# A change to a kernel

A Trainium2 kernel in Tile. Each change is traced through the code before it is run; then its result is given, and at the end why.

## The inputs

From the reference program:

~~~python
D_MODEL = 1024
BATCH = 1
SEQ = 1024
DEPTH = 2
DEC_BATCH = 8
DEC_SEQ = 8
PAST_LEN = 8192
PAGE_SIZE = 128
N_MIXERS = 2
N_A = (DEPTH + 1) // 2
N_B = DEPTH // 2
CONV_A = 3
CONV_B = 31
D_FF = ((8 * D_MODEL // 3 + 255) // 256) * 256
PLE_DIM = 256
RMS_EPS = 1e-6
LN_EPS = 1e-5
kernel_name = "hybrid_shortconv_conformer_decoder_step"
_first_inputs = setup_inputs
_narrow_inputs = setup_inputs
_drawn_inputs = setup_inputs
def setup_inputs(seed: int = 0) -> dict:
    key = jax.random.key(seed)
    ks = iter(jax.random.split(key, 40))
    f32 = jnp.float32
    D = D_MODEL
    def nrm(shape, scale):
        return jax.random.normal(next(ks), shape, f32) * scale
    def gain(shape):
        return 1.0 + nrm(shape, 0.01)
    return {
        "x_prompt": nrm((BATCH, SEQ, D), 1.0),
        "x_sample": nrm((DEC_BATCH, DEC_SEQ, D), 1.0),
        "p_prompt": nrm((DEPTH, BATCH, SEQ, PLE_DIM), 1.0),
        "p_sample": nrm((DEPTH, DEC_BATCH, DEC_SEQ, PLE_DIM), 1.0),
        "state_conv_a": nrm((N_A, DEC_BATCH, CONV_A - 1, D), 1.0),
        "state_conv_b": nrm((N_B, DEC_BATCH, CONV_B - 1, D), 0.5),
        "g_mix": gain((DEPTH, D)),
        "g_ffn": gain((DEPTH, D)),
        "g_ple": gain((DEPTH, D)),
        "g_final": gain((D,)),
        "a_w_in": nrm((N_A, D, 3 * D), D ** -0.5),
        "a_conv": nrm((N_A, CONV_A, D), CONV_A ** -0.5),
        "a_w_out": nrm((N_A, D, D), D ** -0.5),
        "b_w_pw1": nrm((N_B, D, 2 * D), D ** -0.5),
        "b_b_pw1": nrm((N_B, 2 * D), 0.01),
        "b_conv": nrm((N_B, CONV_B, D), CONV_B ** -0.5),
        "b_b_conv": nrm((N_B, D), 0.01),
        "b_ln_g": gain((N_B, D)),
        "b_ln_b": nrm((N_B, D), 0.01),
        "b_w_pw2": nrm((N_B, D, D), D ** -0.5),
        "b_b_pw2": nrm((N_B, D), 0.01),
        "ffn_w_gu": nrm((DEPTH, D, 2 * D_FF), D ** -0.5),
        "ffn_w_down": nrm((DEPTH, D_FF, D), D_FF ** -0.5),
        "ple_w_gate": nrm((DEPTH, D, D), D ** -0.5),
        "ple_w_proj": nrm((DEPTH, PLE_DIM, D), PLE_DIM ** -0.5),
    }
def setup_inputs(seed=0):
    import zlib
    import numpy as np
    out = dict(_first_inputs(seed))
    spreads = {}
    factors = {}
    for name, (base, spread) in spreads.items():
        noise = np.random.default_rng([zlib.crc32(name.encode()), seed]).standard_normal(out[name].shape)
        drawn = base * np.exp(spread * noise) if base else spread * noise
        out[name] = __import__('jax').numpy.asarray(drawn.astype(out[name].dtype))
    for name, factor in factors.items():
        out[name] = (out[name] * factor).astype(out[name].dtype)
    return out
def setup_inputs(seed=0):
    out = dict(_narrow_inputs(seed))
    wider = {'g_mix': 3.67,
     'g_ffn': 8.83,
     'g_ple': 12.0,
     'g_final': 6.4,
     'b_b_pw1': 5.84,
     'b_b_conv': 8.81,
     'b_ln_g': 12.0,
     'b_ln_b': 12.0,
     'b_b_pw2': 11.21}
    for name, times in wider.items():
        mean = out[name].mean()
        out[name] = (mean + times * (out[name] - mean)).astype(out[name].dtype)
    return out
def setup_inputs(seed=0):
    import zlib
    import numpy as np
    out = dict(_drawn_inputs(seed))
    spreads = {}
    factors = {'g_ple': 2.738}
    for name, (base, spread) in spreads.items():
        noise = np.random.default_rng([zlib.crc32(name.encode()), seed]).standard_normal(out[name].shape)
        drawn = base * np.exp(spread * noise) if base else spread * noise
        out[name] = __import__('jax').numpy.asarray(drawn.astype(out[name].dtype))
    for name, factor in factors.items():
        out[name] = (out[name] * factor).astype(out[name].dtype)
    return out
~~~

## The kernel

This version passes the check below. Parts that the changes do not touch are left out, as marked.

~~~python
from collections import deque
from contextlib import ExitStack
import numpy as np
import concourse.bacc as bacc
import concourse.bass as bass
import concourse.tile as tile
from concourse import mybir
from concourse._compat import with_exitstack
from concourse._compat import with_exitstack
from concourse._compat import with_exitstack
from concourse.bass_utils import run_bass_kernel_spmd
F32 = mybir.dt.float32
# ... lines 13 to 15 left out
PSUM = bass.MemoryType.PSUM
P = 128
D = 1024
KD = D // P
DFF = 2816
KF = DFF // P
PLE = 256
KP = PLE // P
SEQ = 1024
NS = 8
LS = 8
T = SEQ + NS * LS
CA = 3
CB = 31
HALF = 512
# ... lines 31 to 36 stand in the diff
    ("g_mix", 2 * KD), ("g_ffn", 2 * KD), ("g_ple", 2 * KD), ("g_final", KD),
    ("a_conv", CA * KD), ("b_b_pw1", 2 * KD), ("b_conv", CB * KD), ("b_b_conv", KD),
    ("b_ln_g", KD), ("b_ln_b", KD), ("b_b_pw2", KD),
):
    _V[_name] = _nv
    _nv += _n
NV = _nv
LA = CA - 1
LB = CB - 1
UA0_COLS = LA + SEQ + NS * (LA + LS)
SMP_A = LA + SEQ
UA_COLS = LB + HALF
UB_COLS = LB + HALF + NS * (LB + LS)
# ... lines 50 to 59 stand in the diff
GJ = Group(0, T, [(0, 288), (288, 512), (800, 288)], 224, 1536)
GA = Group(0, HALF, [(0, HALF)], 0, 512)
GB = Group(HALF, TB, [(0, TB // 2), (TB // 2, TB // 2)], HALF - TB // 2, 1024)
def hidden_order(split):
    starts = np.cumsum([0] + split).tolist()
    ops = [("up", i) for i in range(split[0])]
    for b, n in enumerate(split):
        nxt = range(starts[b + 1], starts[b + 2]) if b + 1 < len(split) else range(0)
        if len(nxt):
            ops.append(("up", nxt[0]))
        ops.append(("down", b, starts[b], n))
        ops += [("up", i) for i in nxt[1:]]
    return ops
def ple_order():
    ops = [("gate", 0), ("gate", 1), ("proj", 0)]
    for j in range(2, KD):
        ops += [("gate", j), ("proj", j - 1)]
    return ops + [("proj", KD - 1)]
def smp(a):
    return a.rearrange("p (s c) -> p s c", s=NS)
class Net:
    RAW, RING = 2, 3
    def __init__(self, ctx, tc, xT, wall, pT, sa, sb, vecs, yT, sa_p, sa_s, sb_p, sb_s):
        self.ctx, self.tc, self.nc = ctx, tc, tc.nc
# ... lines 84 to 95 stand in the diff
            t = self.pw.tile([P, KD * P], F32, name="wraw", tag="wraw", bufs=self.RAW)
            self.nc.sync.dma_start(t, self.wall[self.order[self.n_raw]])
            self.raw[self.n_raw] = t
            self.n_raw += 1
    def prep_to(self, n):
        nc = self.nc
        while self.n_prep < min(n, len(self.order)):
            u = self.n_prep
            self.fetch_to(u + 1)
            raw = self.raw.pop(u)
            hi = self.pw.tile([P, KD * P], F32R, name="whi", tag="whi", bufs=self.RING)
            lo = self.pw.tile([P, KD * P], F32R, name="wlo", tag="wlo", bufs=self.RING)
            nc.scalar.activation(hi, raw, AF.Copy)
            nc.gpsimd.tensor_tensor(lo, raw, hi.bitcast(F32), ALU.subtract)
            self.hi[u], self.lo[u] = hi, lo
            self.n_prep += 1
# ... lines 112 to 152 stand in the diff
    def split(self, dst, src, scale=None):
        nc = self.nc
        nc.scalar.activation(dst[:, 0], src, AF.Copy, scale=1.0 if scale is None else scale)
        if scale is None:
            nc.vector.tensor_tensor(dst[:, 1], src, dst[:, 0].bitcast(F32), ALU.subtract)
        else:
            nc.vector.scalar_tensor_tensor(
                dst[:, 1], src, scale, dst[:, 0].bitcast(F32), ALU.mult, ALU.subtract)
    def tmp(self, g, name="t"):
        return self.pt.tile([P, self.TW], F32, name=name, tag="t")[:, :g.n]
# ... lines 163 to 169 stand in the diff
        nc = self.nc
        acc = self.sqacc[:, g.off:g.off + g.n]
        if j == 0:
            nc.scalar.activation(acc, self.hs(g, j), AF.Square)
        else:
            sq = self.tmp(g, "sq")
            nc.scalar.activation(sq, self.hs(g, j), AF.Square)
            nc.gpsimd.tensor_tensor(acc, acc, sq, ALU.add)
    def ones_mm(self, ps, src):
        self.nc.tensor.matmul(ps, self.ones, src, start=True, stop=True)
    def rsqrt(self, v, out, g):
        nc = self.nc
        e = self.tmp(g, "nt")
        nc.scalar.activation(out, v, AF.Abs_reciprocal_sqrt)
        nc.vector.tensor_tensor(e, out, out, ALU.mult)
# ... lines 185 to 206 stand in the diff
    def add_h(self, g, j, ps, bias=None):
        h = self.hs(g, j)
        if bias is None:
# ... lines 210 to 233 stand in the diff
            q = self.tmp(g)
            for k in reversed(range(CA)):
                for o, i in ((q[:, :SEQ], u[:, k:k + SEQ]), (smp(q[:, SEQ:]), usm[:, :, k:k + LS])):
                    if k == CA - 1:
                        nc.scalar.activation(o, i, AF.Copy, scale=w[:, k:k + 1])
# ... lines 239 to 252 stand in the diff
                continue
            _, b, k0, n = op
# ... lines 255 to 267 stand in the diff
            t = self.tmp(g)
            def gate(ps):
                nc.vector.tensor_tensor(t, ps, r, ALU.mult)
                nc.scalar.activation(t, t, AF.Silu)
                nc.gpsimd.tensor_tensor(t, t, r, ALU.mult)
                self.after(bg)
            psg = self.item(g, y)
            if f == 0:
                psu = self.item(g, y, mid=lambda: self.rms(g))
                gate(psg)
            else:
                gate(psg)
                psu = self.item(g, y)
            nc.vector.tensor_tensor(t, psu, t, ALU.mult)
            a = self.pX.tile([P, 2, self.TW], F32R, name="act", tag="X")[:, :, :g.n]
            nc.scalar.activation(a[:, 0], t, AF.Copy)
# ... lines 284 to 310 stand in the diff
                ps = self.item(g, y, mid=(lambda: self.rms(g)) if j == 1 else None)
                if j == 0:
# ... lines 313 to 335 stand in the diff
            if g is GA:
                u = self.ua[j] = self.pua.tile([P, UA_COLS], F32, name=f"ua{j}")
                ub = self.ub[j] = self.pub.tile([P, UB_COLS], F32, name=f"ub{j}")
                nc.gpsimd.memset(u[:, :LB], 0.0)
                nc.sync.dma_start(ub[:, SMP_B:], self.sb[j])
            else:
                u = ub = self.ub[j]
            t = self.tmp(g)
            def gate(ps):
                nc.vector.tensor_tensor(t, ps, r, ALU.mult)
                nc.scalar.activation(t, t, AF.Sigmoid, bias=self.vec("b_b_pw1", KD + j))
                self.after(bg)
            psg = self.item(g, y)
            if j == 0:
                psa = self.item(g, y, mid=lambda: self.rms(g))
                gate(psg)
            else:
                gate(psg)
                psa = self.item(g, y)
            q = self.tmp(g)
            nc.vector.tensor_tensor(q, psa, r, ALU.mult)
            ba = self.vec("b_b_pw1", j)
            nc.vector.scalar_tensor_tensor(
                u[:, LB:LB + HALF], q[:, :HALF], ba, t[:, :HALF], ALU.add, ALU.mult)
            if g is GA:
                nc.scalar.activation(ub[:, :LB], u[:, HALF:], AF.Copy)
            else:
                ubs = smp(ub[:, SMP_B:])
                nc.vector.scalar_tensor_tensor(
                    ubs[:, :, LB:], smp(q[:, HALF:]), ba, smp(t[:, HALF:]), ALU.add, ALU.mult)
# ... lines 366 to 388 stand in the diff
            nc.scalar.activation(pr, u[:, k:k + HALF], AF.Copy, scale=w[:, k:k + 1])
            if i == 0:
# ... lines 391 to 438 stand in the diff
        nc = self.nc
        z = self.z(g, j)
# ... lines 441 to 448 stand in the diff
            self.pe_later.append([2, mean])
            return
        sq = self.tmp(g, "sq")
# ... lines 452 to 468 stand in the diff
        nc.vector.tensor_tensor(z, z, self.rs, ALU.mult)
        nc.scalar.activation(
# ... lines 471 to 485 stand in the diff
            h, h, self.vec("g_final", j), self.rg(g), ALU.mult, ALU.mult)
        self.nc.sync.dma_start(self.yT[j][:, g.off:g.off + g.n], h)
    def run(self):
        nc, tc, ctx = self.nc, self.tc, self.ctx
        def pool(name, c=ctx, side="left", space=None, bufs=1):
            kw = {} if space is None else {"space": space}
            return c.enter_context(tc.tile_pool(name=name, bufs=bufs, side=side, reuse_waits="tile", **kw))
        cst = pool("const")
        self.v = cst.tile([P, NV], F32, name="vecs_sb")
        self.ones = cst.tile([P, P], F32, name="ones")
        ph = pool("h")
        self.pw = pool("w")
        pst = pool("stat")
        self.r = pst.tile([P, T], F32, name="r")
# ... lines 500 to 603 stand in the diff
    BG_FFN = 3.0
@with_exitstack
def net(ctx, tc, *args):
    with tc.manual_schedule():
        Net(ctx, tc, *args).run()
_INS = ["xT", "wall", "pT", "sa", "sb", "vecs"]
_OUTS = {
    "yT": (KD, P, T), "sa_p": (KD, P, LA), "sa_s": (KD, P, NS * LA),
    "sb_p": (KD, P, LB), "sb_s": (KD, P, NS * LB),
}
def _blocks(w):
    k, m = w.shape
    return w.reshape(k // P, P, m // P, P).transpose(0, 2, 1, 3)
def _layout(i):
    f = {k: np.asarray(v) for k, v in i.items()}
    units = []
    def hidden(ups, down, split):
        for op in hidden_order(split):
            if op[0] == "up":
                for w, m in ups:
                    units.append(w[:, m + op[1]])
            else:
                _, _, k0, n = op
                units.append(down[k0:k0 + n].transpose(1, 0, 2, 3).reshape(-1, P, P))
# ... lines 628 to 649 stand in the diff
        return np.ascontiguousarray(x.T).reshape(-1, P, T)
    def state(s, n):
        pad = np.concatenate([s, np.zeros((NS, LS, D), s.dtype)], 1)
        return np.ascontiguousarray(pad.transpose(2, 0, 1)).reshape(KD, P, NS * (n + LS))
    def cols(v):
        return v.reshape(-1, P).T
    def taps(w):
        return w.reshape(-1, KD, P).transpose(2, 1, 0).reshape(P, -1)
    vecs = np.concatenate([
        cols(f["g_mix"]), cols(f["g_ffn"]), cols(f["g_ple"]), cols(f["g_final"]),
        taps(f["a_conv"]), cols(f["b_b_pw1"]), taps(f["b_conv"]), cols(f["b_b_conv"]),
        cols(f["b_ln_g"]), cols(f["b_ln_b"]), cols(f["b_b_pw2"])], 1)
    return {
        "xT": tokens(f["x_prompt"], f["x_sample"]),
        "wall": wall,
        "pT": np.stack([tokens(f["p_prompt"][l], f["p_sample"][l]) for l in range(2)]),
        "sa": state(f["state_conv_a"][0], LA),
        "sb": state(f["state_conv_b"][0], LB),
        "vecs": vecs,
    }
def kernel(**inputs):
# ... lines 671 to 677 left out
    y = np.ascontiguousarray(r["yT"].reshape(D, T).T)
    def state(s, n):
        return np.ascontiguousarray(s.reshape(D, -1, n).transpose(1, 2, 0))[None]
# ... lines 681 to 684 left out
~~~

## The check

Each version is built for the chip and then run in the instruction-level simulator with its race detector on. The run must end, and the outputs must be finite and agree with the reference within bounds. A version can fail by a data race, a semaphore race, a deadlock, NaN or inf, wrong values, a read of memory that it has not written, or a refusal by the build. The simulator fills memory that was never written with NaN and refuses most reads of bytes that still belong to an earlier tile. Tile gives a tile its slot at its first write; tiles of one tag take their slots in the order in which the code first writes them, while other ready work may be reordered; a deadlock over slots is found when the kernel is built. The race detector takes semaphore waits and drains, with what follows from them, as order. Queue order serves between TensorE's matmuls and transposes, except in the row-tile case below; on another engine it does not order a compute instruction's write after an earlier compute instruction's read, whatever the distance. It also counts as data races, when nothing orders them, two engines on one PSUM bank and 32-partition quadrant, reads included; two matmuls from different row tiles of one tiling mode into one bank and quadrant; and two Pool instructions in which different Q7 cores both read or both write the same 16 partitions, the cores being counted from each operand's start partition. A wait on an engine's compute instruction covers its earlier compute instructions. Most reads of SBUF or PSUM bytes last written under another tensor's name are refused, padding included.

## Change 1, to the kernel above

~~~diff
--- before.py
+++ after.py
@@ -31,6 +31,8 @@
 TB = T - HALF
 RMS_EPS = 1e-6
 LN_EPS = 1e-5
+POOL_TAPS = 7
+HALF_TILE = 9.0
 _V = {}
 _nv = 0
 for _name, _n in (
@@ -50,10 +52,11 @@
 SMP_B = LB + HALF
 FFN_SPLIT = [3, 2, 2, 3, 3, 3, 3, 3]
 MIX_SPLIT = [2, 3, 3]
-N_UNITS_0 = 4 * KD + 3 * KF + KD + 2
+N_UNITS_0 = 4 * KD + 3 * KF
+N_PLE = KD + KP
 N_PW1 = 2 * KD
-N_UNITS_1 = KD + 3 * KF + KD + 2
-N_UNITS = N_UNITS_0 + N_PW1 + N_UNITS_1
+N_UNITS_1 = KD + 3 * KF + KD
+N_UNITS = N_UNITS_0 + N_PLE + N_PW1 + KP + N_UNITS_1
 class Group:
     def __init__(self, off, n, chunks, base, width):
         self.off, self.n, self.chunks, self.base, self.width = off, n, chunks, base, width
@@ -84,12 +87,16 @@
         self.xT, self.wall, self.pT, self.sa, self.sb, self.vecs = xT, wall, pT, sa, sb, vecs
         self.yT, self.sa_p, self.sa_s, self.sb_p, self.sb_s = yT, sa_p, sa_s, sb_p, sb_s
         first = list(range(N_UNITS_0))
-        pw1 = list(range(N_UNITS_0, N_UNITS_0 + N_PW1))
-        rest = list(range(N_UNITS_0 + N_PW1, N_UNITS))
-        self.order = first + pw1 + pw1 + rest + rest
+        middle = list(range(N_UNITS_0, N_UNITS_0 + N_PLE + N_PW1))
+        proj = list(range(middle[-1] + 1, N_UNITS - N_UNITS_1))
+        rest = list(range(N_UNITS - N_UNITS_1, N_UNITS))
+        self.order = first + 2 * middle + proj + 2 * rest
         self.raw, self.hi, self.lo = {}, {}, {}
         self.n_raw = self.n_prep = self.blk = 0
         self.bg = deque()
+        self.shift_late = True
+        self.lanes = [deque(), deque()]
+        self.lane_cost = [0.0, HALF_TILE]
         self.pe_later = []
     def fetch_to(self, n):
         while self.n_raw < min(n, len(self.order)):
@@ -112,41 +119,72 @@
             self.fetch_to(u + 1 + self.RAW)
             self.hi.pop(u - self.RING, None)
             self.lo.pop(u - self.RING, None)
-    def item(self, g, rhs, mid=None):
-        nc = self.nc
-        ps = self.pps.tile([P, g.width], F32, name="ps", tag="ps")
+    def block(self, g, ps, blk, x, first, last):
+        u, s = divmod(blk, KD)
+        whi = self.hi[u][:, s * P:(s + 1) * P]
+        wlo = self.lo[u][:, s * P:(s + 1) * P]
+        for i, (w, part) in enumerate(((whi, 0), (whi, 1), (wlo, 0))):
+            for c, n in g.chunks:
+                self.nc.tensor.matmul(
+                    ps[:, g.base + c:g.base + c + n], w, x[:, part, c:c + n],
+                    start=(first and i == 0), stop=(last and i == 2),
+                )
+    def psum(self, g):
+        return self.pps.tile([P, g.width], F32, name="ps", tag="ps")
+    def item(self, g, rhs, mid=None, at=4):
+        ps = self.psum(g)
         for k, x in enumerate(rhs):
-            u, s = divmod(self.blk, KD)
+            self.prep_to(self.blk // KD + self.RING)
+            self.block(g, ps, self.blk, x, k == 0, k == len(rhs) - 1)
             self.blk += 1
-            self.prep_to(u + self.RING)
-            whi = self.hi[u][:, s * P:(s + 1) * P]
-            wlo = self.lo[u][:, s * P:(s + 1) * P]
-            for w, part in ((whi, 0), (whi, 1), (wlo, 0)):
-                for c, n in g.chunks:
-                    nc.tensor.matmul(
-                        ps[:, g.base + c:g.base + c + n], w, x[:, part, c:c + n],
-                        start=(k == 0 and w is whi and part == 0),
-                        stop=(k == len(rhs) - 1 and w is wlo),
-                    )
-            if mid is not None and k == 0:
+            if mid is not None and k == at:
                 mid()
         return ps[:, g.base:g.base + g.n]
-    def after(self, budget=0.0):
+    def pair(self, g, rhs):
+        ps = [self.psum(g) for _ in range(2)]
+        self.prep_to(self.blk // KD + self.RING)
+        for k, x in enumerate(rhs):
+            for i in range(2):
+                self.block(g, ps[i], self.blk + i * len(rhs) + k, x, k == 0, k == len(rhs) - 1)
+        self.blk += 2 * len(rhs)
+        return [p[:, g.base:g.base + g.n] for p in ps]
+    def later(self):
         for e in list(self.pe_later):
             e[0] -= 1
             if e[0] <= 0:
                 self.pe_later.remove(e)
                 e[1]()
-        while budget > 0 and self.bg:
-            cost, fn = self.bg.popleft()
-            fn()
-            budget -= cost
+    def next_bg(self):
+        if self.bg:
+            return self.bg.popleft()
+        live = [i for i in range(2) if self.lanes[i]]
+        if not live:
+            return None
+        if len(live) == 1:
+            i = live[0]
+            self.lane_cost[1 - i] = max(self.lane_cost[1 - i], self.lane_cost[i] - HALF_TILE)
+        else:
+            i = 0 if self.lane_cost[0] <= self.lane_cost[1] else 1
+        step = self.lanes[i].popleft()
+        self.lane_cost[i] += step[0]
+        return step
+    def after(self, budget=0.0):
+        self.later()
+        while budget > 0:
+            step = self.next_bg()
+            if step is None:
+                break
+            step[1]()
+            budget -= step[0]
     def drain(self):
-        while self.bg or self.pe_later:
-            while self.pe_later:
-                self.pe_later.pop(0)[1]()
-            if self.bg:
-                self.bg.popleft()[1]()
+        while True:
+            step = self.next_bg()
+            if step is not None:
+                step[1]()
+            elif self.pe_later:
+                self.later()
+            else:
+                break
     def vec(self, name, j, n=1):
         c = _V[name] + j * n
         return self.v[:, c:c + n]
@@ -163,7 +201,10 @@
     def hs(self, g, j):
         return self.h[j][:, g.off:g.off + g.n]
     def norm_split(self, g, j, gain):
-        y = self.pY.tile([P, 2, self.TW], F32R, name="hn", tag="Y")[:, :, :g.n]
+        if self.pYA is not None and g is GA:
+            y = self.pYA.tile([P, 2, HALF], F32R, name="hna", tag="YA")
+        else:
+            y = self.pY.tile([P, 2, self.YW], F32R, name="hn", tag="Y")[:, :, :g.n]
         self.split(y, self.hs(g, j), gain)
         return y
     def norm_stat(self, g, j):
@@ -185,22 +226,24 @@
         nc.vector.tensor_tensor(e, e, v, ALU.mult)
         nc.vector.tensor_scalar(e, e, -0.5, 1.5, ALU.mult, ALU.add)
         nc.vector.tensor_tensor(out, out, e, ALU.mult)
-    def sum_p(self, g, src):
-        ps = self.pm.tile([P, 1024], F32, name="st", tag="st", bufs=1)
+    def sum_p(self, g, src, use):
         for c, n in g.chunks:
-            self.ones_mm(ps[:, g.base + c:g.base + c + n], src[:, c:c + n])
-        return ps[:, g.base:g.base + g.n]
+            ps = self.pps.tile([P, self.PSW], F32, name="ps", tag="ps")[:, :n]
+            self.ones_mm(ps, src[:, c:c + n])
+            use(ps, slice(c, c + n))
     def rms(self, g):
         nc = self.nc
         v = self.tmp(g, "nv")
         sq = self.sqacc[:, g.off:g.off + g.n]
+        def use(ps, c):
+            nc.vector.tensor_scalar(v[:, c], ps, 1.0 / D, RMS_EPS, ALU.mult, ALU.add)
         if g is GJ:
             for c, n, tag in ((0, 512, "m1"), (512, 512, "m2"), (1024, 64, "m1")):
                 ps = self.pps.tile([P, 512], F32, name="st", tag=tag, bufs=1)[:, :n]
                 self.ones_mm(ps, sq[:, c:c + n])
-                nc.vector.tensor_scalar(v[:, c:c + n], ps, 1.0 / D, RMS_EPS, ALU.mult, ALU.add)
+                use(ps, slice(c, c + n))
         else:
-            nc.vector.tensor_scalar(v, self.sum_p(g, sq), 1.0 / D, RMS_EPS, ALU.mult, ALU.add)
+            self.sum_p(g, sq, use)
         self.rsqrt(v, self.rg(g), g)
     def rg(self, g):
         return self.r[:, g.off:g.off + g.n]
@@ -210,24 +253,30 @@
             self.nc.vector.tensor_tensor(h, ps, h, ALU.add)
         else:
             self.nc.vector.scalar_tensor_tensor(h, ps, bias, h, ALU.add, ALU.add)
-    def mixer_a(self):
+    def mixer_a(self, y):
         nc = self.nc
         g = GJ
-        y = self.y
         r = self.rg(g)
+        self.r2 = self.pu0.tile([P, T], F32, name="r2", bufs=1)
         acts = {}
         def up(f):
-            u = self.pt.tile([P, UA0_COLS], F32, name="u0", tag="u0", bufs=2)
+            u = self.pu0.tile([P, UA0_COLS], F32, name="u0", tag="u0")
             nc.gpsimd.memset(u[:, 0:LA], 0.0)
             nc.sync.dma_start(u[:, SMP_A:], self.sa[f])
             usm = smp(u[:, SMP_A:])
-            psc = self.item(g, y)
-            psh = self.item(g, y, mid=(lambda: self.rms(g)) if f == 0 else None)
+            if f == 0:
+                psc, psh = self.pair(g, y)
+            else:
+                psc, psh = self.item(g, y), self.item(g, y)
             t = self.tmp(g)
-            nc.vector.tensor_tensor(t, psc, r, ALU.mult)
-            nc.gpsimd.tensor_tensor(t, t, r, ALU.mult)
+            nc.scalar.activation(t, psc, AF.Copy)
             nc.vector.tensor_tensor(u[:, LA:LA + SEQ], psh[:, :SEQ], t[:, :SEQ], ALU.mult)
             nc.vector.tensor_tensor(usm[:, :, LA:], smp(psh[:, SEQ:]), smp(t[:, SEQ:]), ALU.mult)
+            if f == 0:
+                psb = self.item(g, y, mid=lambda: self.rms(g), at=0)
+                nc.vector.tensor_tensor(self.r2, r, r, ALU.mult)
+            for o, i in ((u[:, LA:LA + SEQ], self.r2[:, :SEQ]), (usm[:, :, LA:], smp(self.r2[:, SEQ:]))):
+                nc.gpsimd.tensor_tensor(o, o, i, ALU.mult)
             nc.sync.dma_start(self.sa_p[f], u[:, SEQ:SEQ + LA])
             nc.sync.dma_start(smp(self.sa_s[f]), usm[:, :, LS:])
             w = self.vec("a_conv", f, CA)
@@ -239,14 +288,16 @@
                     else:
                         nc.vector.scalar_tensor_tensor(o, i, w[:, k:k + 1], o, ALU.mult, ALU.add)
             nc.gpsimd.tensor_tensor(q, q, r, ALU.mult)
-            psb = self.item(g, y)
+            if f:
+                psb = self.item(g, y)
             nc.vector.tensor_tensor(q, psb, q, ALU.mult)
             a = self.pX.tile([P, 2, T], F32R, name="act", tag="X")
             self.split(a, q)
             acts[f] = a
-        self.hidden(g, MIX_SPLIT, up, acts, 0, "g_ffn", 0)
-    def hidden(self, g, split, up, acts, layer, gain, bg):
-        self_y = []
+        return self.hidden(g, MIX_SPLIT, up, acts, 0, "g_ffn")
+    def hidden(self, g, split, up, acts, layer, gain, bg=0.0, swap=lambda: None, groups=None):
+        groups = groups or [g]
+        out = {q: [] for q in groups}
         for op in hidden_order(split):
             if op[0] == "up":
                 up(op[1])
@@ -255,13 +306,15 @@
             for j in range(KD):
                 self.add_h(g, j, self.item(g, [acts[k0 + i] for i in range(n)]))
                 if b == len(split) - 1:
-                    self_y.append(self.norm_split(g, j, self.vec(gain, layer * KD + j)))
+                    if j == 0:
+                        swap()
+                    for q in groups:
+                        out[q].append(self.norm_split(q, j, self.vec(gain, layer * KD + j)))
                     self.norm_stat(g, j)
                 self.after(bg * n / KD)
-        self.y = self_y
-    def ffn(self, g, layer, bg=0.0):
-        nc = self.nc
-        y = self.y
+        return [out[q] for q in groups]
+    def ffn(self, g, layer, y, bg=0.0, **kw):
+        nc = self.nc
         r = self.rg(g)
         acts = {}
         def up(f):
@@ -284,27 +337,31 @@
             nc.vector.tensor_tensor(a[:, 1], t, a[:, 0].bitcast(F32), ALU.subtract)
             self.after(bg)
             acts[f] = a
-        self.hidden(g, FFN_SPLIT, up, acts, layer, "g_ple", bg)
-    def ple(self, g, layer, ahead=None, done=None, bg=0.0):
-        nc = self.nc
-        y = self.y
-        p, t = [], {}
-        r = self.rg(g)
+        return self.hidden(g, FFN_SPLIT, up, acts, layer, "g_ple", bg, **kw)
+    def load_p(self, g, layer, pool):
+        p = []
         for k in range(KP):
             raw = self.tmp(g, "praw")
-            nc.sync.dma_start(raw, self.pT[layer, k][:, g.off:g.off + g.n])
-            p.append(self.pX.tile([P, 2, self.TW], F32R, name="p", tag="X")[:, :, :g.n])
+            self.nc.sync.dma_start(raw, self.pT[layer, k][:, g.off:g.off + g.n])
+            p.append(pool.tile([P, 2, self.TW], F32R, name="p", tag="X")[:, :, :g.n])
             self.split(p[k], raw)
-        def gate(j, ps):
-            t[j] = self.tmp(g)
-            nc.vector.tensor_tensor(t[j], ps, r, ALU.mult)
-            nc.scalar.activation(t[j], t[j], AF.Sigmoid)
+        return p
+    def gate(self, g, ps):
+        t = self.tmp(g)
+        self.nc.vector.tensor_tensor(t, ps, self.rg(g), ALU.mult)
+        self.nc.scalar.activation(t, t, AF.Sigmoid)
+        return t
+    def ple0(self, g, y, pool, bg=0.0):
+        nc = self.nc
+        out, t = [], {}
+        p = self.load_p(g, 0, pool)
+        norm = lambda j: out.append(self.norm_split(g, j, self.vec("g_mix", KD + j)))
         def proj(j, ps):
             nc.vector.tensor_tensor(t[j], ps, t[j], ALU.mult)
             nc.vector.tensor_tensor(self.hs(g, j), self.hs(g, j), t.pop(j), ALU.add)
+            if j >= KD - 2:
+                norm(j)
             self.norm_stat(g, j)
-            if done is not None:
-                done(j)
         held = None
         for op, j in ple_order():
             if op == "gate":
@@ -313,23 +370,58 @@
                     held = ps
                     continue
                 if j == 1:
-                    gate(0, held)
-                gate(j, ps)
-                self.after(bg)
+                    t[0] = self.gate(g, held)
+                t[j] = self.gate(g, ps)
+                self.after(bg if j < KD - 1 else 0.0)
             else:
                 ps = self.item(g, p)
                 if j == KD - 2:
                     held = ps
                     continue
                 if j == KD - 1:
-                    if ahead is not None:
-                        ahead()
+                    for k in range(KD - 2):
+                        norm(k)
                     proj(KD - 2, held)
                 proj(j, ps)
+                self.after(bg / 3)
+        return out
+    def proj1(self, p, bg):
+        nc = self.nc
+        for j in range(KD):
+            self.pp[j] = self.pd.tile([P, T], F32, name=f"pp{j}")
+            for g in (GA, GB):
+                ps = self.item(g, p[g])
+                if g is GA:
+                    self.blk -= KP
+                t = self.tmp(g)
+                nc.scalar.activation(t, ps, AF.Copy)
+                nc.sync.dma_start(self.pp[j][:, g.off:g.off + g.n], t)
                 self.after(bg)
-    ACT_TAPS = 2
-    POOL_TAPS = 6
-    def pw1(self, g, y, bg):
+    def ple1(self, g, y, bg=0.0):
+        nc = self.nc
+        def load(j):
+            t = self.ppl.tile([P, TB], F32, name="pl", tag="pl", bufs=3)[:, :g.n]
+            nc.sync.dma_start(t, self.pp[j][:, g.off:g.off + g.n])
+            return t
+        def evac(j, ps):
+            t = self.gate(g, ps)
+            nc.gpsimd.tensor_tensor(t, t, pl.pop(j), ALU.mult)
+            nc.vector.tensor_tensor(self.hs(g, j), self.hs(g, j), t, ALU.add)
+            self.norm_stat(g, j)
+        pl = {j: load(j) for j in range(2)}
+        held = None
+        for j in range(KD):
+            if j + 2 < KD:
+                pl[j + 2] = load(j + 2)
+            ps = self.item(g, y, mid=(lambda: self.rms(g)) if j == 1 else None)
+            if j == 0:
+                held = ps
+                continue
+            if j == 1:
+                evac(0, held)
+            evac(j, ps)
+            self.after(bg)
+    def pw1(self, g, y, bg, done=None):
         nc = self.nc
         r = self.rg(g)
         for j in range(KD):
@@ -366,23 +458,25 @@
                 nc.sync.dma_start(self.sb_p[j], ub[:, SMP_B - LB:SMP_B])
                 nc.sync.dma_start(smp(self.sb_s[j]), ubs[:, :, LS:])
             if g is GA:
-                self.conv(g, j)
+                self.conv(g, j, done if j == KD - 1 else None)
             self.after(bg)
-    def conv(self, g, j):
+    def conv(self, g, j, done=None):
         nc = self.nc
         u = self.ua[j] if g is GA else self.ub[j]
         w = self.vec("b_conv", j, CB)
+        b = self.vec("b_b_conv", j)
         z = u[:, LB:LB + HALF]
+        us = smp(u[:, SMP_B:]) if g is GB else None
         st = {}
-        bg = self.bg.append
-        pool = list(range(self.ACT_TAPS, self.ACT_TAPS + self.POOL_TAPS))
-        rest = list(range(self.ACT_TAPS + self.POOL_TAPS, CB))
+        lane = self.lanes[j % 2].append
+        pool = list(range(1, 1 + POOL_TAPS))
+        rest = list(range(1 + POOL_TAPS, CB))
         def begin():
-            st["acc"] = [
-                self.pm.tile([P, HALF], F32, name="acc", tag=m, bufs=1) for m in ("m1", "m2")]
-            nc.scalar.activation(
-                st["acc"][0], u[:, 0:HALF], AF.Identity, scale=w[:, 0:1], bias=self.vec("b_b_conv", j))
-            nc.scalar.activation(st["acc"][1], u[:, 1:1 + HALF], AF.Copy, scale=w[:, 1:2])
+            st["acc"] = self.pm.tile([P, HALF], F32, name="acc", tag=f"m{j % 2}", bufs=1)
+            nc.scalar.activation(st["acc"], u[:, 0:HALF], AF.Identity, scale=w[:, 0:1], bias=b)
+            if g is GB:
+                st["sm"] = self.pc.tile([P, NS, LS], F32, name="accs", tag=f"accs{j % 2}", bufs=1)
+                nc.scalar.activation(st["sm"], us[:, :, 0:LS], AF.Identity, scale=w[:, 0:1], bias=b)
         def pool_tap(i):
             k = pool[i]
             pr = self.pc.tile([P, HALF], F32, name="prod", tag="prod" if i else "accp", bufs=2)
@@ -391,48 +485,40 @@
                 st["pool"] = pr
             else:
                 nc.gpsimd.tensor_tensor(st["pool"], st["pool"], pr, ALU.add)
-            if i == len(pool) - 1 and j:
-                nc.gpsimd.tensor_tensor(st["pool"], st["pool"], self.c[:, :HALF], ALU.subtract)
-        def tap(i):
-            k, acc = rest[i], st["acc"][i % 2]
-            nc.vector.scalar_tensor_tensor(acc, u[:, k:k + HALF], w[:, k:k + 1], acc, ALU.mult, ALU.add)
+        def tap(k):
+            nc.vector.scalar_tensor_tensor(
+                st["acc"], u[:, k:k + HALF], w[:, k:k + 1], st["acc"], ALU.mult, ALU.add)
+        def sample_tap(k):
+            nc.vector.scalar_tensor_tensor(
+                st["sm"], us[:, :, k:k + LS], w[:, k:k + 1], st["sm"], ALU.mult, ALU.add)
+        def shift():
+            while self.shift_late:
+                self.later()
+            nc.gpsimd.tensor_tensor(st["pool"], st["pool"], self.c[:, :HALF], ALU.subtract)
         def end():
-            nc.vector.tensor_tensor(st["pool"], st["acc"][1], st["pool"], ALU.add)
-            nc.vector.tensor_tensor(z, st["acc"][0], st["pool"], ALU.add)
-        bg((0.1, begin))
-        for i in range(len(rest)):
+            nc.vector.tensor_tensor(z, st["acc"], st["pool"], ALU.add)
+            if g is GB:
+                zs = smp(u[:, SMP_B:SMP_B + NS * LS])
+                if j:
+                    nc.vector.tensor_tensor(zs, st["sm"], smp(self.c[:, HALF:TB]), ALU.subtract)
+                else:
+                    nc.vector.tensor_copy(zs, st["sm"])
+        lane((0.1, begin))
+        for i, k in enumerate(rest):
             if i % 3 == 0 and i // 3 < len(pool):
-                bg((0.1, lambda i=i // 3: pool_tap(i)))
-            bg((0.7, lambda i=i: tap(i)))
-        bg((1.4, end))
+                lane((0.1, lambda i=i // 3: pool_tap(i)))
+            if i == len(rest) - 1 and j:
+                lane((0.0, shift))
+            lane((0.7, lambda k=k: tap(k)))
+            if g is GB:
+                lane((0.2, lambda k=k: sample_tap(k)))
         if g is GB:
-            self.conv_sample(j)
-        bg((0.1, lambda: self.ln_stats(g, j)))
-    def conv_sample(self, j):
-        nc = self.nc
-        u = self.ub[j]
-        w = self.vec("b_conv", j, CB)
-        us = smp(u[:, SMP_B:])
-        st = {}
-        def begin():
-            st["acc"] = [self.pc.tile([P, NS, LS], F32, name="accs", tag=f"accs{i}", bufs=1) for i in range(2)]
-            nc.scalar.activation(
-                st["acc"][0], us[:, :, 0:LS], AF.Identity, scale=w[:, 0:1], bias=self.vec("b_b_conv", j))
-            nc.scalar.activation(st["acc"][1], us[:, :, 1:1 + LS], AF.Copy, scale=w[:, 1:2])
-        def tap(k):
-            acc = st["acc"][k % 2]
-            nc.vector.scalar_tensor_tensor(
-                acc, us[:, :, k:k + LS], w[:, k:k + 1], acc, ALU.mult, ALU.add)
-        def end():
-            z = u[:, SMP_B:SMP_B + NS * LS]
-            flat = [a.rearrange("p s c -> p (s c)") for a in st["acc"]]
-            if j:
-                nc.vector.tensor_tensor(flat[1], flat[1], self.c[:, HALF:TB], ALU.subtract)
-            nc.vector.tensor_tensor(z, flat[0], flat[1], ALU.add)
-        self.bg.append((0.1, begin))
-        for k in range(2, CB):
-            self.bg.append((0.25, lambda k=k: tap(k)))
-        self.bg.append((0.3, end))
+            for k in pool:
+                lane((0.3, lambda k=k: sample_tap(k)))
+        lane((0.8, end))
+        lane((0.1, lambda: self.ln_stats(g, j)))
+        if done is not None:
+            lane((0.1, done))
     def z(self, g, j):
         return (self.ua if g is GA else self.ub)[j][:, LB:LB + g.n]
     def ln_stats(self, g, j):
@@ -441,8 +527,10 @@
         if j == 0:
             self.s1, self.s2, self.c = (
                 self.pc.tile([P, TB], F32, name=n, tag=n, bufs=1)[:, :g.n] for n in ("s1", "s2", "c"))
+            self.shift_late = True
             def mean():
-                nc.scalar.activation(self.c, self.sum_p(g, z), AF.Copy, scale=1.0 / P)
+                self.shift_late = False
+                self.sum_p(g, z, lambda ps, c: nc.scalar.activation(self.c[:, c], ps, AF.Copy, scale=1.0 / P))
                 nc.gpsimd.tensor_tensor(z, z, self.c, ALU.subtract)
                 nc.scalar.activation(self.s2, z, AF.Square)
                 nc.scalar.activation(self.s1, z, AF.Copy)
@@ -452,17 +540,22 @@
         nc.scalar.activation(sq, z, AF.Square)
         nc.gpsimd.tensor_tensor(self.s1, self.s1, z, ALU.add)
         nc.gpsimd.tensor_tensor(self.s2, self.s2, sq, ALU.add)
-    def ln_factors(self, g):
+    def ln_factors(self, g, then):
         nc = self.nc
         mu = self.mu = self.pc.tile([P, TB], F32, name="mu", tag="c", bufs=1)[:, :g.n]
         rs = self.rs = self.pc.tile([P, TB], F32, name="rs", tag="rs", bufs=1)[:, :g.n]
-        v, e = self.tmp(g, "nv"), self.tmp(g, "nm")
-        nc.vector.tensor_scalar(mu, self.sum_p(g, self.s1), 1.0 / D, None, ALU.mult)
-        nc.vector.tensor_tensor(e, mu, mu, ALU.mult)
-        nc.vector.scalar_tensor_tensor(v, self.sum_p(g, self.s2), 1.0 / D, e, ALU.mult, ALU.subtract)
-        nc.vector.tensor_scalar(v, v, LN_EPS, None, ALU.add)
-        self.rsqrt(v, rs, g)
-    def ln_apply(self, g, j, pool, tag):
+        def one():
+            self.sum_p(g, self.s1, lambda ps, c: nc.vector.tensor_scalar(mu[:, c], ps, 1.0 / D, None, ALU.mult))
+        def two():
+            v, e = self.tmp(g, "nv"), self.tmp(g, "nm")
+            nc.vector.tensor_tensor(e, mu, mu, ALU.mult)
+            self.sum_p(g, self.s2, lambda ps, c: nc.vector.scalar_tensor_tensor(
+                v[:, c], ps, 1.0 / D, e[:, c], ALU.mult, ALU.subtract))
+            nc.vector.tensor_scalar(v, v, LN_EPS, None, ALU.add)
+            self.rsqrt(v, rs, g)
+            then()
+        self.pe_later += [[2, one], [4, two]]
+    def ln_apply(self, g, j, pool, tag, out):
         nc = self.nc
         z = self.z(g, j)
         nc.gpsimd.tensor_tensor(z, z, self.mu, ALU.subtract)
@@ -471,15 +564,15 @@
             z, z, AF.Silu, scale=self.vec("b_ln_g", j), bias=self.vec("b_ln_b", j))
         a = pool.tile([P, 2, TB], F32R, name="cact", tag=tag)[:, :, :g.n]
         self.split(a, z)
-        self.cact.append(a)
-    def pw2(self, g, bg=0.0, mid=None):
-        x, y = self.cact, []
+        out.append(a)
+    def pw2(self, g, x, bg=0.0, mid=None):
+        y = []
         for j in range(KD):
             self.add_h(g, j, self.item(g, x, mid=mid if j == 1 else None), self.vec("b_b_pw2", j))
             y.append(self.norm_split(g, j, self.vec("g_ffn", KD + j)))
             self.norm_stat(g, j)
             self.after(bg)
-        self.y = y
+        return y
     def final(self, g, j):
         h = self.hs(g, j)
         self.nc.vector.scalar_tensor_tensor(
@@ -500,104 +593,106 @@
         self.sqacc = pst.tile([P, T], F32, name="sqacc")
         self.h = {}
         nc.vector.memset(self.ones, 1.0)
+        nc.sync.dma_start(self.v, self.vecs)
         for j in range(KD):
             self.h[j] = ph.tile([P, T], F32, name=f"h{j}")
             nc.sync.dma_start(self.h[j], self.xT[j])
             if j == 0:
-                nc.sync.dma_start(self.v, self.vecs)
                 self.fetch_to(self.RAW)
-        c_x, c_y, c_t, c_ps = (ExitStack() for _ in range(4))
-        self.TW = T
+        c_x, c_y, c_t, c_u, c_ps = (ExitStack() for _ in range(5))
+        self.TW = self.YW = T
+        self.pYA = None
         self.pps = pool("ps_j", c_ps, space=PSUM, bufs=2)
         self.pY = pool("y_j", c_y, side="right", bufs=KD)
-        self.pX = pool("x_j", c_x, side="right", bufs=4)
+        self.pX = pool("x_j", c_x, bufs=4)
         self.pt = pool("t_j", c_t, bufs=4)
-        self.y = []
+        self.pu0 = pool("u0", c_u, bufs=2)
+        y = []
         for j in range(KD):
-            self.y.append(self.norm_split(GJ, j, self.vec("g_mix", j)))
+            y.append(self.norm_split(GJ, j, self.vec("g_mix", j)))
             if j == 0:
-                self.prep_to(1)
+                self.prep_to(2)
             self.norm_stat(GJ, j)
-        self.mixer_a()
-        self.ffn(GJ, 0)
-        ya, yb = [], []
+        [y] = self.mixer_a(y)
+        c_u.close()
         c_ya = ExitStack()
-        def split_a(j):
-            y = self.pYA.tile([P, 2, HALF], F32R, name="hna", tag="YA")
-            self.split(y, self.hs(GA, j), self.vec("g_mix", KD + j))
-            ya.append(y)
-        def split_b(j):
-            y = self.pY.tile([P, 2, TB], F32R, name="hnb", tag="Y")
-            self.split(y, self.hs(GB, j), self.vec("g_mix", KD + j))
-            yb.append(y)
-        def ahead():
-            c_x.close()
+        def swap():
             c_y.close()
+            self.YW = TB
             self.pY = pool("y", side="right", bufs=KD)
             self.pYA = pool("y_a", c_ya, side="right", bufs=KD)
-            for j in range(KD - 2):
-                split_a(j)
-        self.ple(GJ, 0, ahead, lambda j: split_a(j) if j >= KD - 2 else None)
+        ya, yb = self.ffn(GJ, 0, y, swap=swap, groups=[GA, GB])
         c_t.close()
+        c_x.close()
         c_ps.close()
         self.TW = TB
-        c_ps, c_m, c_ua, c_x = (ExitStack() for _ in range(4))
+        c_m, c_ua, c_p, c_ps = (ExitStack() for _ in range(4))
         self.pm = pool("ps_m", c_m, space=PSUM)
-        self.pps = pool("ps_a0", c_ps, space=PSUM, bufs=4)
+        self.pd = pool("dram", space=bass.MemoryType.DRAM)
+        self.pp = {}
         self.pub = pool("ub")
         self.pc = pool("conv")
-        self.pt = pool("t", bufs=5)
+        self.pt = pool("t", bufs=self.T_BUFS)
+        self.pps = pool("ps_a0", c_ps, space=PSUM, bufs=6)
+        self.PSW = GA.width
+        ya = self.ple0(GA, ya, pool("p", c_p, bufs=2))
+        c_p.close()
         self.pua = pool("ua", c_ua)
         self.ua, self.ub = {}, {}
-        for j in range(KD):
-            self.bg.append((0.7, lambda j=j: split_b(j)))
-        self.pw1(GA, ya, self.BG_PW1A)
-        assert len(yb) == KD
+        cact = []
+        def apply_a():
+            for j in range(KD):
+                self.bg.append((1.3, lambda j=j: self.ln_apply(GA, j, self.pX, "C" if j < 4 else "X", cact)))
+        self.pw1(GA, ya, self.BG_PW1A, lambda: self.ln_factors(GA, apply_a))
         c_ya.close()
-        self.pX = pool("x", side="right", bufs=4)
+        self.pYA = None
         c_ps.close()
         c_ps = ExitStack()
-        self.pps = pool("ps_b0", c_ps, space=PSUM, bufs=2)
-        self.cact = []
-        self.bg.append((9.0, lambda: self.pe_later.append([1, lambda: self.ln_factors(GA)])))
-        for j in range(KD):
-            self.bg.append((1.3, lambda j=j: self.ln_apply(GA, j, self.pX, "X" if j < 4 else "C")))
+        self.pX = pool("x", side="right", bufs=4)
+        self.pps = pool("ps_b0", c_ps, space=PSUM, bufs=3)
+        self.PSW = GB.width
+        yb = self.ple0(GB, yb, self.pX, bg=self.BG_PLE)
+        p = {g: self.load_p(g, 1, self.pX) for g in (GA, GB)}
         self.pw1(GB, yb, self.BG_PW1B)
+        self.proj1(p, self.BG_PROJ)
         self.drain()
         c_ua.close()
         c_ps.close()
         c_ps = ExitStack()
-        self.pps = pool("ps_a", c_ps, space=PSUM, bufs=4)
-        px2 = pool("x2")
+        self.pps = pool("ps_a", c_ps, space=PSUM, bufs=6)
+        self.PSW = GA.width
+        px2 = self.ppl = pool("x2")
+        cact_b = []
+        def apply_b():
+            for j in range(KD - 2):
+                self.bg.append((1.3, lambda j=j: self.ln_apply(
+                    GB, j, *((self.pX, "C") if j < 4 else (px2, f"x{j}")), cact_b)))
         for j in range(KD):
-            self.conv(GB, j)
-        x_a = self.cact
-        self.bg.append((9.0, lambda: self.pe_later.append([1, lambda: self.ln_factors(GB)])))
-        cact_b = []
-        for j in range(KD - 2):
-            self.bg.append((1.3, lambda j=j: self.ln_apply(GB, j, *((self.pX, "C") if j < 4 else (px2, f"x{j}")))))
-        self.pw2(GA, self.BG_PW2)
-        self.cact = []
-        self.ffn(GA, 1, self.BG_FFN)
+            self.conv(GB, j, (lambda: self.ln_factors(GB, apply_b)) if j == KD - 1 else None)
+        y = self.pw2(GA, cact, self.BG_PW2)
+        [y] = self.ffn(GA, 1, y, self.BG_FFN)
         self.drain()
-        self.ple(GA, 1)
         for j in range(KD - 2, KD):
-            self.ln_apply(GB, j, self.pX, "X")
+            self.bg.append((1.3, lambda j=j: self.ln_apply(GB, j, self.pX, "X", cact_b)))
+        self.ple1(GA, y, bg=1.3)
+        self.drain()
         c_ps.close()
         c_m.close()
-        self.pps = pool("ps_b", space=PSUM, bufs=3)
-        self.pm = pool("ps_mb", space=PSUM)
+        self.pps = pool("ps_b", space=PSUM, bufs=4)
+        self.PSW = GB.width
         def factors_a():
             self.rms(GA)
             for j in range(KD):
                 self.bg.append((0.7, lambda j=j: self.final(GA, j)))
-        self.pw2(GB, 1.0, mid=factors_a)
-        self.drain()
-        self.ffn(GB, 1)
-        self.ple(GB, 1)
+        y = self.pw2(GB, cact_b, 1.0, mid=factors_a)
+        [y] = self.ffn(GB, 1, y, 1.0)
+        self.ple1(GB, y)
         self.rms(GB)
         for j in range(KD):
             self.final(GB, j)
+    T_BUFS = 5
+    BG_PLE = 4.0
+    BG_PROJ = 2.0
     BG_PW1A = 3.6
     BG_PW1B = 4.2
     BG_PW2 = 2.5
@@ -628,22 +723,22 @@
     def ffn(layer):
         gu = _blocks(f["ffn_w_gu"][layer])
         hidden([(gu, 0), (gu, KF)], _blocks(f["ffn_w_down"][layer]), FFN_SPLIT)
-    def ple(layer):
-        ws = {"gate": _blocks(f["ple_w_gate"][layer]), "proj": _blocks(f["ple_w_proj"][layer])}
-        for op, j in ple_order():
-            units.append(ws[op][:, j])
+    gate = [_blocks(w) for w in f["ple_w_gate"]]
+    proj = [_blocks(w) for w in f["ple_w_proj"]]
     w_in = _blocks(f["a_w_in"][0])
     hidden([(w_in, KD), (w_in, 2 * KD), (w_in, 0)], _blocks(f["a_w_out"][0]), MIX_SPLIT)
     ffn(0)
-    ple(0)
+    for op, j in ple_order():
+        units.append((gate if op == "gate" else proj)[0][:, j])
     w1 = _blocks(f["b_w_pw1"][0])
     for j in range(KD):
         units += [w1[:, KD + j], w1[:, j]]
+    units += [proj[1][:, j] for j in range(KD)]
     w2 = _blocks(f["b_w_pw2"][0])
     for j in range(KD):
         units.append(w2[:, j])
     ffn(1)
-    ple(1)
+    units += [gate[1][:, j] for j in range(KD)]
     wall = np.concatenate(units, 0).reshape(N_UNITS, KD, P, P).transpose(0, 2, 1, 3).reshape(N_UNITS, P, KD * P)
     def tokens(prompt, sample):
         x = np.concatenate([prompt.reshape(SEQ, -1), sample.reshape(NS * LS, -1)], 0)
~~~

### Trace

1. Hunks in order.
- Constants: `POOL_TAPS`, `HALF_TILE`, new unit counts.
- `Net.__init__`: unit order, two lanes, `shift_late`.
- `item`/`block`/`pair`/`psum`, and `later`/`next_bg`/`after`/`drain`.
- `norm_split` chooses tag YA or Y. `sum_p` uses tag `ps` with a callback, and `rms` follows.
- `mixer_a`: `r2`, pair at f=0, pool `u0`. `hidden` takes `swap` and `groups`.
- `ple` becomes `load_p`, `gate`, `ple0`, `proj1` (a DRAM pool) and `ple1`.
- `pw1`/`conv`: one PSUM accumulator per lane, `shift`, sample taps merged in.
- `ln_stats`, `ln_factors` (split over `pe_later`), `ln_apply`, `pw2`.
- `run`: pools, phases, budgets. `_layout`: unit order.

2. Unit counts. First is 4·8+3·22 = 98. `N_PLE` is 10 (8 gate units, 8·2 proj blocks = 2 units). pw1 is 16, proj of layer 1 is 2, the rest is 8+66+8 = 82. `N_UNITS` = 208. `middle` = 98..123, `proj` = 124..125, `rest` = 126..207. `_layout` appends in that order. `proj1` rewinds `self.blk -= KP` after GA, so both groups use the same two blocks. This agrees.

3. Tag `ps` has 2 slots, psc and psh. The later `psb` takes psc's slot after `nc.scalar.activation(t, psc, AF.Copy)`. The algebra is psc·psh·r², then the conv, then ·r·psb. The old form had the same factors. `r2` is written by `tensor_tensor(self.r2, r, r)` before the Pool multiply reads it. Closed.

4. Space. Base: constants 2016, h 34816, w 32768, stat 8704, in all 78304. Joint phase: y 69632, x 34816, t 17408, u0 8896 (two slots of 4424 bytes, each padded to 4448) + r2 4352, total 213408. That is 416 bytes above 208 KiB. The earlier version in `pw1(GB)` held 78304 + ub 27136 + conv 17920 + t 11520 + ua 17408 + y 36864 + x (tags X and C) 36864 = 226016 and built, so the limit of this build is at least that. The later phases of the new version come to the same 226016 (`x2` is 6912 + 9216 = 16128, under ua's 17408). The swap is 36864+32768 = 69632, equal to `y_j`. Space closes.

5. PSUM. `ps_j` is 2·3 banks + m1 + m2 = 8. `ps_a0` is 6 + m0, m1 = 8. `ps_b0` is 3·2 + 2 = 8. `ps_a` is 6 + 2. `ps_b` is 4·2 = 8 with `ps_m` closed. In `rms(GB)` the held item, the running item and one chunk tile use 3 slots. The second chunk can follow the first chunk's Vector read, if slots come from the free ones, as they do.

6. Does `while self.shift_late: self.later()` spin for ever? It needs `ln_stats(g, 0)` emitted first. Lane 0 starts at cost 0, lane 1 at 9. Conv 0 reaches `ln_stats` at about 17.7. Lane 1's shift for j=1 lies at 9 + 0.1 + 0.7 + 22·0.7 = 25.2. Lane 0 is the cheaper one until its statistics are out. At GB the lanes start about 9 apart again (71.3 against 80.3), and `ln_stats(GB, 0)` sets `shift_late = True` before that shift. Closed.

7. Lane buffers. One `accp` is live per lane, with bufs 2. `m0`/`m1` and `accs0`/`accs1` have one slot per lane, and each lane is sequential. `zs` is written in `end`, after all sample taps. Closed.

8. Temporaries, tag t, 5 slots. In `ple0` at `after`, t[j-1] and t[j] are live, and `two` adds v, e and nt, making 5. It fits.

9. Tag X of pool `x`, `bufs=4`. The writers are `ple0`'s `p` (2 tiles, released once `ple0(GB)` ends) and then `p = {g: self.load_p(g, 1, self.pX) for g in (GA, GB)}`, which is KP·2 = 4 tiles. This line stands before `self.pw1(GB, ...)`. Their readers are the matmuls of `self.item(g, p[g])` in `proj1`, for every j from 0 to 7. So all four X slots are taken from before `pw1(GB)` until the items of `proj1` at j=7.

10. Question: can another X tile be written in that span? `apply_a` queues `self.ln_apply(GA, j, self.pX, "C" if j < 4 else "X", cact)`. For j=4 the first write is the ScalarE copy in `self.split(a, z)`. It is harmless if emitted after the j=7 items of `proj1`, for instance in `self.drain()`.

11. When is it emitted? One GA conv costs 0.1 + 7·0.1 + 23·0.7 + 0.8 + 0.1 = 17.8. Eight cost 142.4, and `done` adds 0.1. Budgets without any overshoot:
- `pw1(GA)`: 16 calls of `after(3.6)`, the first with empty lanes, give 15·3.6 = 54.
- `ple0(GB)`: 6 gates (j=1..6) at 4.0 and 7 proj calls at 1.33 give 33.3.
- `pw1(GB)`: 16·4.2 = 67.2.

The sum is 154.5, above 142.5. `after` never spends less than its budget while work exists, so `ln_factors(GA, apply_a)` runs inside `pw1(GB)` at the latest.

12. `self.pe_later += [[2, one], [4, two]]` needs four more `later()` calls. These come in the rest of `pw1(GB)` or, at worst, in the first four of `proj1`'s 16 `after(2.0)` calls. `then()` fills `bg`, which `next_bg` prefers. Each `after(2.0)` takes two steps of 1.3, so j=4 is emitted at most two or three calls later. With overshoot it comes even earlier, near the end of `pw1(GB)`. On either count it precedes the j=7 items.

13. Consequence. ScalarE meets `nc.scalar.activation(dst[:, 0], src, ...)` for the j=4 `cact` tile and waits for an X slot. ScalarE is strict FIFO according to the Trainium skill's PSUM page, and under `manual_schedule` the instructions stand as written. Behind the wait stand `nc.scalar.activation(hi, raw, AF.Copy)` for coming weights, if any, and `proj1`'s evacuation `nc.scalar.activation(t, ps, AF.Copy)`. The tensor engine has only 3 `ps` slots in `ps_b0`, so it cannot reach the j=7 items whose reads free the X slots. ScalarE waits on those reads, and they wait on ScalarE. The cycle is closed.

14. Could C tiles or the j<4 applications free an X slot? C is another tag with its own 4 slots. The tiles in `p` are read again on every j, so none is released early. The suspicion stands.

15. Remaining places. `pp[j]` is written in both halves before `ple1` reads it, and each `pl` tile is loaded before use. The tail `ln_apply(GB, 6..7)` in tag X comes after `ffn(GA)` has released its acts. No fault is found there.

16. Weighing. The slot cycle on tag X follows from printed budgets, with about 12 units spare before `proj1` and a further 32 inside it. It does not depend on timing and is found when slots are assigned at build. No space, operand or data fault comes ahead of it. The forecast is a deadlock, between the j=4 `ln_apply` of GA and the four layer-1 `p` tiles.

Verdict before the run: it deadlocks (chance of passing: 5 in 100).

### Result

The version deadlocked.

~~~text
DeadlockException: Deadlock detected!
Tile cact_11732 (needed by I-11733, InstActivation from kernel.py::193) is waiting for a slot of tag 'X' of pool 'x' (bufs=4); all of that tag's slots are held by p_10567, p_10572, p_10577, p_10582.
Tile ps_11797 (needed by I-11798, InstMatmult from kernel.py::128) is waiting for a slot of tag 'ps' (without tag= or offset=, a tile's tag is its name) of pool 'ps_b0' (bufs=3); all of that tag's slots are held by ps_11754, ps_11770, ps_11787.
Tile wraw_11759 (needed by I-11760, InstDMACopy from kernel.py::104) is waiting for a slot of tag 'wraw' (without tag= or offset=, a tile's tag is its name) of pool 'w' (bufs=2); all of that tag's slots are held by wraw_11579, wraw_11673.
If the tiles on a line above must be live at the same time, raise bufs= for their tag or give some of them another tag.
  line 770, in kernel: with tile.TileContext(nc) as tc:
~~~

## Trying a fix

Steps 9 to 13 found this fault: `cact_11732` is GA's j=4 tile, and `p_10567`, `p_10572`, `p_10577`, `p_10582` fill tag X until the j=7 items of `proj1`; `ps_11797` and `wraw_11759` wait in the same jam. GA's X applications must be emitted after `proj1`.

~~~diff
--- before.py
+++ after.py
@@ -641,8 +641,8 @@
         self.ua, self.ub = {}, {}
         cact = []
-        def apply_a():
-            for j in range(KD):
+        def apply_a(js):
+            for j in js:
                 self.bg.append((1.3, lambda j=j: self.ln_apply(GA, j, self.pX, "C" if j < 4 else "X", cact)))
-        self.pw1(GA, ya, self.BG_PW1A, lambda: self.ln_factors(GA, apply_a))
+        self.pw1(GA, ya, self.BG_PW1A, lambda: self.ln_factors(GA, lambda: apply_a(range(4))))
         c_ya.close()
         self.pYA = None
@@ -656,4 +656,6 @@
         self.pw1(GB, yb, self.BG_PW1B)
         self.proj1(p, self.BG_PROJ)
+        self.drain()
+        apply_a(range(4, KD))
         self.drain()
         c_ua.close()
~~~

Only the four C tiles are now written beside `p`. The X tiles come after every read of `p`, and the first `drain` keeps `cact` in order 0 to 7. `ua` closes after the second. No tile, pool or byte is added. The main risk is a fault behind the deadlock: `ple1` loads a fourth `pl` tile with three slots, but item 1 already has its weights, so `evac(0)` can free one. A pass is likely. Chance of passing: 83 in 100.

The patched version passed the check.

The patched version passes; it was not run on a chip. The patch cures the fault, because the four tag X applications are emitted once the `p` tiles are dead. It gives up their overlap with `proj1`, and the drain before them would hold any remaining background steps ahead of them. The pass agrees with the forecast that the fourth `pl` load closes no cycle. The added drain was not tested alone.

## Why change 1 failed

The rule comes from the message and from `manual_schedule`: a tile whose tag has no free slot waits, and under `manual_schedule` so does whatever stands behind its first write on that engine. The reads that release the slots must not depend on anything behind that write. Before the change, tags X and C of pool `x` were used only by GA's eight `cact` tiles, four in each, up to the end of the `self.drain()` after `pw1(GB, ...)`. The layer-1 `p` tiles were loaded later, in `ple`.

On a chip. The build stops while the instructions are being ordered, so no program exists and nothing reaches a chip.

The trace in hindsight. The forecast was right, and by the real cause. Steps 9 to 13 decided it and hold: the lives of the four `p` tiles, and the budgets of 154.5 against 142.5.

One number in step 6 is false. Step 6 says "71.3 against 80.3". Lane 0 ends at 4·17.8 = 71.2, and the last adjustment takes 80.2 − 9.0 = 71.2 before `done` adds 0.1 to lane 1. Step 6 also says that lane 0 is the cheaper one until its statistics are out. That is false: `next_bg` takes the lane with the lower cost, so once lane 0 passes lane 1's starting cost the two lanes alternate. The statistics still come first, because 17.7 is below 25.2. The conclusion there does not change.

Step 8 counts the three temporaries of `two` beside those of `ple0`. That case does not arise: by the costs of step 11, GA's `two` is emitted only after `ple0(GB)` has ended, and GB's later still. The conclusion that the temporaries fit stands.

The result also shows that the loop on `shift_late` in step 6 ended for GA, since the waiting `cact` tile is written only after all the GA convolutions. The patched version keeps the loop and passes, so it ends for GB too. Step 4's conclusion that space closes is borne out, since the patched version builds with the same pools.

To carry over. When work from a budgeted background queue allocates in a tag that foreground tiles also fill, add up the budgets to find where it is emitted, and compare that point with the last reader of the tiles holding the slots.
